# A change to a kernel

A Trainium2 kernel in raw Bass. Each change is traced through the code before it is run; then its result is given, and at the end why.

## The inputs

From the reference program:

~~~python
D_MODEL = 1024
BATCH = 1
SEQ = 1024
DEPTH = 2
DEC_BATCH = 8
DEC_SEQ = 8
PAST_LEN = 1024
PAGE_SIZE = 128
HEAD_DIM = 64
BLK = 128
DILATED = ((128, 1), (512, 4), (2048, 16))
N_DIL = len(DILATED)
H_A = D_MODEL // (2 * HEAD_DIM)
D_A = H_A * HEAD_DIM
QKV_A = N_DIL * 3 * D_A
D_B = D_MODEL // 2
GROUP_CH = 16
G_B = D_B // GROUP_CH
N_STATE = 64
H_C = D_MODEL // HEAD_DIM
KV_C = H_C // 4
WIN_C = 128
D_FF = 4 * D_MODEL
D_PLE = 256
N_AB = (DEPTH + 1) // 2
N_C = DEPTH // 2
RMS_EPS = 1e-6
NEG_INF = -1e30
kernel_name = 'hybrid_dilated_s5_sinkswa_decoder_step'
~~~

The reference program's inputs, by name, type and shape:

~~~text
x_prompt: float32 [1, 1024, 1024]
x_sample: float32 [8, 8, 1024]
cache_a1_kv: float32 [1, 8, 2, 128, 8, 64]
cache_a2_kv: float32 [1, 8, 2, 512, 8, 64]
cache_a3_kv: float32 [1, 8, 2, 1024, 8, 64]
state_b_re: float32 [1, 8, 32, 64]
state_b_im: float32 [1, 8, 32, 64]
cache_c_kv: float32 [1, 8, 2, 128, 4, 64]
p_prompt: float32 [2, 1, 1024, 256]
p_sample: float32 [2, 8, 8, 256]
w_in_ab: float32 [1, 1024, 5120]
w_out_ab: float32 [1, 1024, 1024]
ssm_a_re: float32 [1, 32, 64]
ssm_a_im: float32 [1, 32, 64]
ssm_log_dt: float32 [1, 32]
ssm_b_re: float32 [1, 32, 64, 16]
ssm_b_im: float32 [1, 32, 64, 16]
ssm_c_re: float32 [1, 32, 16, 64]
ssm_c_im: float32 [1, 32, 16, 64]
ssm_d: float32 [1, 512]
w_glu: float32 [1, 512, 512]
b_glu: float32 [1, 512]
w_in_c: float32 [1, 1024, 1536]
sinks_c: float32 [1, 16]
w_out_c: float32 [1, 1024, 1024]
g_pre_mix: float32 [2, 1024]
g_post_mix: float32 [2, 1024]
g_pre_ffn: float32 [2, 1024]
g_post_ffn: float32 [2, 1024]
g_ple: float32 [2, 1024]
w_ff1: float32 [2, 1024, 4096]
w_ff2: float32 [2, 4096, 1024]
w_ple: float32 [2, 256, 1024]
w_ple_gate: float32 [2, 1024, 1024]
~~~

## The kernel

This version passes the check below. Parts that the changes do not touch are left out, as marked.

~~~python
from contextlib import ExitStack, contextmanager
import concourse.bass as bass
from concourse import mybir
from concourse.alu_op_type import AluOpType as ALU
F32 = mybir.dt.float32
F32R = mybir.dt.float32r
ACT = mybir.ActivationFunctionType
AX = mybir.AxisListType.X
P = 128
D_MODEL = 1024
KC = D_MODEL // P
HEAD_DIM = 64
N_STATE = 64
H_A = 8
H_C = 16
NB, NS = 8, 8
SAMPLE = NB * NS
SEQ = 1024
# ... lines 19 to 29 left out
ROW = 528
GAINS = ("pre_mix", "post_mix", "pre_ffn", "post_ffn", "ple")
SK = 128 + 3 * SAMPLE + 512 + 512
# ... lines 33 to 52 left out
class Count:
    def __init__(self, sem):
        self.sem, self.base, self.extra = sem, 0, 0
    @property
    def at(self):
        return self.base + self.extra
    def add(self, n=1):
        self.extra += n
        return self.at
@contextmanager
def turns(eng, n, per):
# ... lines 64 to 68 left out
    for c, k in per.items():
        assert c.extra == k, (c.sem, c.extra, k)
        c.base, c.extra = start[c] + n * k, 0
def build(nc, a):
    x_keep = nc.dram_tensor("x_keep", (P, KC, T), F32).ap()
    og = nc.dram_tensor("og", (3, SEQ, ROW), F32).ap()
# ... lines 75 to 84 left out
    mix = nc.dram_tensor("mix", (SEQ, 512), F32).ap()
    ys_turn = nc.dram_tensor("ys_turn", (NB, NS * 512), F32).ap()
    with ExitStack() as ctx:
        def region(name, cols, *stages):
            made = []
            for stage in stages:
                with ExitStack() as s:
                    for n, c, dt in stage:
                        made.append(s.enter_context(nc.sbuf_tensor(n, [P, c], dt)))
                    assert sum(c for _, c, _ in stage) <= cols, (name, stage)
            whole = ctx.enter_context(nc.sbuf_tensor(name, [P, cols], F32))
            return whole, *made
        def sb(name, cols, dt=F32):
            return ctx.enter_context(nc.sbuf_tensor(name, [P, cols], dt))
        def sem(name):
            return ctx.enter_context(nc.semaphore(name))
        w_raw = sb("w_raw", SLOT)
        w_hi = [sb(f"w_hi{i}", SLOT, F32R) for i in range(2)]
        w_lo = [sb(f"w_lo{i}", SLOT, F32R) for i in range(2)]
        ident, mean, mask, param = sb("ident", P), sb("mean", P), sb("mask", 3 * P), sb("param", N_PARAM)
# ... lines 105 to 118 stand in the diff
             ("sx", 4 * ST * NB, F32)],
            [("ktc_sb", 2048, F32), ("cm_sb", NB * SKC, F32), ("vc_in", 2048, F32)])
        (_, hid_hi0, hid_hi1, hid_lo0, hid_lo1, gate_hi, xd, v_sb, sc, ep, bc, bb, _, xt012, mix_in, ca, ub,
         kc_sb, vc_sb, qc_st, on_c) = region(
# ... lines 123 to 126 left out
            [("v_sb", 9 * 512, F32), ("sc", N_VEC * ST, F32), ("ep", 5 * 9 * ST, F32),
             ("bc", 4 * ST * 16 + 32, F32), ("bb", 2 * ST * 16, F32)],
            [("e2", 9 * 512 + 1296, F32), ("xt012", 3 * 1024, F32)],
            [("mix_in", 4096, F32)],
# ... lines 131 to 151 stand in the diff
        kt_sb = (kt_sb0, kt_sb1)
        psum = ctx.enter_context(nc.psum_tensor("psum", [P, 8, 512], F32))
        raw_in, hi_made, split, slot_done = sem("raw_in"), sem("hi_made"), sem("split"), sem("slot_done")
        full, free = sem("full"), (sem("free0"), sem("free1"))
        const_in = sem("const_in")
        x_half, x_in, x_out, x_made = sem("x_half"), sem("x_in"), sem("x_out"), sem("x_made")
        sq_made, sq_used, sums_read, inv_made = sem("sq_made"), sem("sq_used"), sem("sums_read"), sem("inv_made")
        tail_mm, tail_sq, tail_out, sig_made, kc_used, rst_mm = (
            sem(n) for n in ("tail_mm", "tail_sq", "tail_out", "sig_made", "kc_used", "rst_mm"))
        part_made, part_added, whole_sum = sem("part_made"), sem("part_added"), sem("whole_sum")
        scaled, hi_act, lo_made = sem("scaled"), sem("hi_act"), sem("lo_made")
        dve_own, act_own = sem("dve_own"), sem("act_own")
        q_ready, s_mm, s_masked, max_made, exp_made = (sem(n) for n in ("q_ready", "s_mm", "s_masked", "max_made", "exp_made"))
        pt_mm, pt_taken, pv_mm, o_made, o_out = (sem(n) for n in ("pt_mm", "pt_taken", "pv_mm", "o_made", "o_out"))
        turned, zeroed = sem("turned"), sem("zeroed")
        ss_max, vec_arg = sem("ss_max"), sem("vec_arg")
        out_done, kept, v_out, v_turned = sem("out_done"), sem("kept"), sem("v_out"), sem("v_turned")
        sx_in, vs_in, kv_used, mask_in = sem("sx_in"), sem("vs_in"), sem("kv_used"), sem("mask_in")
        ktc_in, cm_in, vc_here = sem("ktc_in"), sem("cm_in"), sem("vc_here")
        d_spread, us_spread = sem("d_spread"), sem("us_spread")
        k_in, v_in = (sem("k_in0"), sem("k_in1")), (sem("v_in0"), sem("v_in1"))
        qb_made, ss_mm, ss_masked, ss_exp, ss_norm = (sem(n) for n in ("qb_made", "ss_mm", "ss_masked", "ss_exp", "ss_norm"))
        st_mm, st_taken, spv_mm, spv_taken = (sem(n) for n in ("st_mm", "st_taken", "spv_mm", "spv_taken"))
        ssm_in, vec_act, u_out, ca_made, bt_made, bt_mm, b_evict, k_mm, k_evict, k_made, t_made, ca_parked, b_parked, k_parked, t_parked = (
            sem(n) for n in ("ssm_in", "vec_act", "u_out", "ca_made", "bt_made", "bt_mm", "b_evict", "k_mm", "k_evict",
                             "k_made", "t_made", "ca_parked", "b_parked", "k_parked", "t_parked"))
        kz_in, ub_in, bm_in, ubs_in, t_in, h0_in, d_in, ca_in, ys_out, ys_in = (
            sem(n) for n in ("kz_in", "ub_in", "bm_in", "ubs_in", "t_in", "h0_in", "d_in", "ca_in", "ys_out", "ys_in"))
        ut_mm, ut_act, ut_dve, v_mm, v_taken, ys_mm, ys_taken, hp_made, y_mm, y_taken, turn_mm, state_out = (
            sem(n) for n in ("ut_mm", "ut_act", "ut_dve", "v_mm", "v_taken", "ys_mm", "ys_taken", "hp_made", "y_mm",
# ... lines 182 to 189 stand in the diff
        HH, HL = tiles(h_hi, KC), tiles(h_lo, KC)
        GH, XDL, PLE = tiles(gate_hi, KC), tiles(xd_late, KC), tiles(ple, KC)
        SQ, SQ2 = tiles(tmp, 6), tiles(sq2, 2)
        rs2, sq7 = sq2[:, 0:T], sq2[:, T:2 * T]
        HIDH, HIDL = [tiles(t, 2) for t in hid_hi], [tiles(t, 2) for t in hid_lo]
        ZB, ZH, ZL = tiles(zb_, 4), tiles(z_hi, 4), tiles(z_lo, 4)
        CAE, CA = (t[:, :].rearrange("p (c j k n) -> p c j k n", c=2, j=ST, k=9) for t in (ca_e, ca))
        BT = bt[:, :].rearrange("p (c j k) -> p c j k", c=2, j=ST)
        KP = bt[:, :].rearrange("p (j h k) -> p j h k", j=ST, h=2)
        BB = bb[:, :].rearrange("p (c j n) -> p c j n", c=2, j=ST)
        TE, TT = (t[:, :].rearrange("p (c j b) -> p c j b", c=2, j=ST) for t in (t_e, t_tab))
        BM = b_mat[:, :].rearrange("p (c j k) -> p c j k", c=2, j=ST)
        DM = tiles(d_mat, 32)
        UB, UBS, YT = (t[:, :].rearrange("p (s f) -> p s f", s=L_BLK) for t in (ub, ubs, ub))
        UT, H0 = tiles(ut, 32), h0[:, :].rearrange("p (c j n) -> p c j n", c=2, j=ST)
        HV = hv[:, :].rearrange("p (c j n) -> p c j n", c=2, j=ST)
        V_CHUNKS = [(8 * z + j, n) for z in range(2) for j, n in ((0, 3), (3, 3), (6, 2))]
        V, VC, KCT = tiles(v_sb, 9), tiles(vc_sb, 9), tiles(kc_sb, 2)
        G = param[:, 0:80].rearrange("p (l k c) -> p l k c", l=2, k=5)
        QST, QCST = tiles(q_st, 8), tiles(qc_st, 16)
# ... lines 210 to 212 left out
        def prompt_cols(g, i):
            if g == 0:
                return lambda x: x[:, :, bass.ds(SAMPLE + i * P, P)]
            if g == 1:
                return lambda x: x[:, :, bass.ds(SAMPLE + i[1] * 512 + i[0], P, 4)]
            return lambda x: x[:, :, bass.ds(SAMPLE + i, P, 8)]
        def key_cols(g, i, nk):
            if nk == 1:
                return prompt_cols(g, i)
            if g == 0:
                return lambda x: x[:, :, bass.ds(SAMPLE - P + i * P, 2 * P)]
# ... lines 224 to 244 left out
        class Units:
            def __init__(self):
                self.full, self.done, self.free = Count(full), Count(slot_done), (Count(free[0]), Count(free[1]))
            def wait(self, eng, last):
                c = self.done if last else self.full
                eng.wait_ge(c.sem, c.add())
# ... lines 251 to 259 left out
            def per(self, *slots):
# ... lines 261 to 268 left out
        def _(sp):
            spl, stored, units = Count(split), Count(out_done), Units()
            made, oout, keeps = Count(o_made), Count(o_out), Count(kept)
# ... lines 272 to 287 left out
            def store(dst, src):
                sp.dma_start(dst, src).then_inc(out_done, 16)
# ... lines 290 to 302 left out
            def load_keys(n, b):
                sp.dma_start(kt_sb[b][:, :], a["kt_seen"][bass.ds(n, 1), :, :].rearrange("n p c -> p (n c)")).then_inc(k_in[b], 16)
# ... lines 305 to 309 left out
            def load_mask(z):
                c = slice(P, P + 3 * SAMPLE) if z else slice(0, SK)
                sp.dma_start(sm_sb[:, c], a["smask"][z, :, c]).then_inc(mask_in, 16)
# ... lines 313 to 316 left out
            for g in range(3):
# ... lines 318 to 337 left out
                if g == 0:
                    sp.wait_ge(ca_made, 1)
                    sp.dma_start(s5_ca, ca_e[:, :]).then_inc(ca_parked, 16)
                    sp.wait_ge(b_evict, 8)
                    sp.dma_start(s5_b, bm_e[:, :]).then_inc(b_parked, 16)
                    sp.wait_ge(k_made, 1)
                    sp.dma_start(s5_k[:, :, 7 * 16:15 * 16], bt[0:16, :].rearrange("p (g k) -> p g k", g=32)).then_inc(k_parked, 16)
                    feed_to(first + 7)
                    sp.wait_ge(t_made, 1)
                    sp.dma_start(s5_t, t_e[:, :]).then_inc(t_parked, 16)
                elif g == 1:
# ... lines 349 to 369 left out
                def tile(i, nk, before, after, g=g):
                    sp.wait_ge(o_made, made.add())
                    row = og[g]
                    if g == 0:
                        sp.dma_start(row[bass.ds(i * P, P), :], o_st[:, 0:ROW]).then_inc(o_out, 16)
                        oout.add(16)
                    elif g == 1:
# ... lines 377 to 391 stand in the diff
                            load_mask(0)
                        elif t >= 4 and t < 6:
                            load_values(0, 0, (t - 4,))
                sp.wait_ge(out_done, stored.at)
            sp.wait_ge(kept, keeps.at)
            sp.wait_ge(pv_mm, N_A_STEPS)
            sp.dma_start(tiles(qs, 3).rearrange("p g (j t) -> p g j t", j=4), qk_keep[:, :, 0:4, :]).then_inc(sx_in, 16)
            sp.dma_start(tiles(ks_new, 3).rearrange("p g (j t) -> p g j t", j=4),
                         qk_keep[:, :, 4:8, :]).then_inc(sx_in, 16)
            sp.dma_start(vs_new[0:SAMPLE, :], v_keep.rearrange("t g c -> t (g c)")).then_inc(vs_in, 16)
            used, smm, masked = Count(kv_used), Count(ss_mm), Count(ss_masked)
# ... lines 403 to 406 left out
                    load_keys(z * 2 + b, b)
                sp.wait_ge(ss_masked, masked.add())
                load_mask(z)
            def next_values(z):
# ... lines 411 to 427 stand in the diff
                    next_keys(z + 2)
                if z < 3:
                    next_values(z + 1)
# ... lines 431 to 438 stand in the diff
            sp.wait_ge(us_spread, 16 * L_BLK)
            sp.dma_start(ubs[0:NB, :], us_turn).then_inc(ubs_in, 16)
# ... lines 441 to 448 stand in the diff
            sp.wait_ge(ys_taken, 8)
            sp.dma_start(ys_turn, ubs[0:NB, :]).then_inc(ys_out, 16)
            sp.wait_ge(ys_out, 16)
            sp.dma_start(ys[0:SAMPLE, :], ys_turn.rearrange("n (s c) -> (n s) c", s=NS)).then_inc(ys_in, 16)
            sp.wait_ge(state_out, 1)
            store(a["st_s"], st_o[:, 2 * ST:])
            store(a["st_p"], st_o[:, 0:2 * ST])
            sp.wait_ge(y_mm, 4)
            sp.dma_start(mix_in[:, :].rearrange("p (t c) -> p t c", t=8), mix.rearrange("(t p) c -> p t c", p=P)).then_inc(mix_back, 16)
            sp.wait_ge(out_done, stored.at)
            for layer in range(2):
# ... lines 460 to 472 left out
                def copy_batch(n, layer=layer):
                    s = bass.ds(n, 1)
# ... lines 475 to 504 left out
                if layer == 0:
# ... lines 506 to 522 left out
                    sp.wait_ge(o_made, made.add(8))
# ... lines 524 to 532 left out
            sp.wait_ge(o_out, oout.at)
            sp.wait_ge(kept, keeps.at)
        @block.gpsimd
        def _(pool):
            def split_slot(slot, high, low):
# ... lines 538 to 540 left out
                pool.tensor_tensor(low[:, :], w_raw[:, :], high[:, :].bitcast(F32), ALU.subtract).then_inc(split, 1)
# ... lines 542 to 558 left out
        def _(pe):
# ... lines 560 to 698 left out
            def attend(g, heads, keys, vals):
# ... lines 700 to 765 left out
                per = {n_q: steps, n_mask: steps, n_exp: steps, n_ptt: steps, n_pv: steps, n_o: 1}
# ... lines 767 to 1034 left out
        def _(act):
            u, squ, lo, scl, tails, rd = Units(), Count(sq_used), Count(lo_made), Count(scaled), Count(tail_mm), Count(sums_read)
            xm, own = Count(x_made), Count(act_own)
            n_s, n_max, n_ptx, n_pt, n_pv, n_o, n_sc = (Count(s) for s in (s_mm, max_made, pt_mm, pt_mm, pv_mm, o_made, w_dif))
            n_turn, n_out = Count(turned), Count(o_out)
# ... lines 1040 to 1042 left out
            def log_of(dst, src):
                act.activation(dst, src, ACT.Ln, bias=param[:, C_EPS:C_EPS + 1]).then_inc(sums_read, 1)
                rd.add()
            def inverse_root(dst):
                act.wait_ge(sums_read, rd.at)
                act.activation(dst, dst, ACT.Exp, scale=-0.5).then_inc(inv_made, 1)
# ... lines 1049 to 1059 left out
            parts, wholes, squr = Count(part_added), Count(whole_sum), Count(sq_used)
            def high(dst, src, ready, n):
                act.wait_ge(ready, n)
                act.activation(dst, src, ACT.Copy).then_inc(hi_act, 1)
# ... lines 1064 to 1067 left out
            def take(dst, m, last, func=ACT.Copy, **kw):
                u.wait(act, last)
                act.activation(chunked(dst), UNIT[m % 2], func, **kw).then_inc(free[m % 2], 1)
# ... lines 1071 to 1082 left out
            def attend(g, heads):
                steps = heads // 2
                staged = QST if heads == H_A else QCST
                def stage(i, k):
                    late(s_mm, n_s.add() - steps)
                    for par in range(2):
                        rows = 64 * (par if heads == H_A else (k // 2) % 2)
                        q = prompt_cols(g, i)(XA[:, k:k + 1, :])[64 * par:64 * par + 64]
                        mm = act.activation(staged[rows:rows + 64, 2 * k + par:2 * k + par + 1, :], q, ACT.Copy,
                                            scale=HEAD_DIM ** -0.5)
                    mm.then_inc(q_ready, 1)
                def tile(i, nk, before, after):
                    if not before:
                        for k in range(steps):
                            stage(i, k)
                    def exps(k):
                        act.wait_ge(max_made, n_max.add())
                        late(pt_mm, n_ptx.add() - 2)
                        for hh in range(2):
                            h = 2 * k + hh
                            o = (k % 2) * 512 + hh * 256
                            mm = act.activation(pr[:, o:o + nk * P], sm[:, o:o + nk * P], ACT.Exp, bias=stat[:, h:h + 1],
                                                accum_out=stat[:, 16 + h:17 + h])
                        mm.then_inc(exp_made, 1)
                    def turned_out(k, nk):
                        act.wait_ge(pt_mm, n_pt.add())
                        late(pv_mm, n_pv.add() - 2)
                        o = (k % 2) * 512
# ... lines 1111 to 1116 stand in the diff
                    for k in range(steps):
                        if k >= 2:
                            turned_out(k - 2, nk)
                        elif before:
                            turned_out(steps - 2 + k, before[1])
# ... lines 1122 to 1127 stand in the diff
                        act.wait_ge(w_dif, n_sc.add())
                        act.activation(stat[:, 48:64], stat[:, 32:48], ACT.Exp).then_inc(w_exp, 1)
                    if after:
                        stage(after[0], steps - 1)
                    else:
                        turned_out(steps - 2, nk)
# ... lines 1134 to 1142 stand in the diff
            act.wait_ge(ssm_in, 32)
            act.activation(vec(V_DT), vec(V_DT), ACT.Exp).then_inc(vec_act, 1)
            for kc in range(KC):
                act.wait_ge(*((x_half, 16) if kc < 4 else (x_in, 16)))
# ... lines 1147 to 1149 left out
            log_of(chunked(rs[:, :]), UNIT[0])
            inverse_root(rs[:, :])
            norm_highs()
            act.wait_ge(vec_arg, 1)
            act.activation(vec(V_R), vec(V_X), ACT.Exp)
# ... lines 1155 to 1157 left out
            for k in range(1, 9):
                mm = act.activation(RP[:, :, k], vec(V_X), ACT.Exp, scale=float(k))
# ... lines 1160 to 1163 left out
            for g in range(3):
# ... lines 1165 to 1171 left out
                if g == 0:
                    for r in range(8):
                        act.wait_ge(bt_mm, r + 1)
                        act.activation(bm_e[:, 512 * r:512 * r + 512], psum[:, 6 + r % 2, :], ACT.Copy).then_inc(b_evict, 1)
# ... lines 1176 to 1181 left out
                attend(g, H_A)
            smx, stm, kvu = Count(ss_max), Count(st_mm), Count(kv_used)
            PT = tiles(sp_t, 12)
            def pair_exp():
                act.wait_ge(ss_max, smx.add())
                act.activation(s_sb[:, :], s_sb[:, :], ACT.Exp, bias=sstat[:, 0:1], accum_out=sstat[:, 1:2]).then_inc(ss_exp, 1)
# ... lines 1188 to 1194 left out
            for z in range(4):
                pair_probs_turned()
                if z < 3:
                    pair_exp()
# ... lines 1199 to 1211 stand in the diff
            act.wait_ge(ut_mm, 9)
            act.activation(UT[:, :, N_BLK:], psum[:, 4, 0:32 * NB].rearrange("p (g b) -> p g b", g=32), ACT.Copy).then_inc(ut_act, 1)
            act.wait_ge(zeroed, 2)
            for i, (j0, n) in enumerate(V_CHUNKS):
# ... lines 1216 to 1226 left out
            for z in range(2):
# ... lines 1228 to 1232 left out
                if z == 0:
# ... lines 1234 to 1237 left out
                    own.add()
                for r in (2 * z, 2 * z + 1):
# ... lines 1240 to 1242 left out
                    own.add()
                    high(ZH[:, r, :], ZB[:, r, :], act_own, own.at)
# ... lines 1245 to 1263 left out
            for layer in range(2):
                if layer == 1:
                    act.wait_ge(rst_mm, 1)
                    act.activation(rst[:, :], psum[:, 6, 0:72].rearrange("p (t k) -> p t k", k=8)[:, :, 0], ACT.Copy).then_inc(act_own, 1)
                    act.wait_ge(act_own, own.add())
# ... lines 1269 to 1307 left out
                def tail_taken(c):
                    kc, cols = cut(c * KC)
                    if c == 0:
                        act.wait_ge(part_added, parts.at)
# ... lines 1312 to 1413 left out
        def _(dve):
            u, lo, hi, own = Units(), Count(lo_made), Count(hi_act), Count(dve_own)
# ... lines 1416 to 1418 left out
            n_s, n_exp, n_pv, n_out, n_we, n_turn = (Count(s) for s in (s_mm, exp_made, pv_mm, o_out, w_exp, turned))
            def step(ins):
                ins.then_inc(dve_own, 1)
                dve.wait_ge(dve_own, own.add())
# ... lines 1423 to 1427 left out
            def low(dst, src, high_):
                dve.wait_ge(hi_act, hi.add())
                dve.tensor_tensor(dst, src, high_.bitcast(F32), ALU.subtract).then_inc(lo_made, 1)
# ... lines 1431 to 1434 left out
            def add_part(half, squares=TMP):
                dve.wait_ge(part_made, pm.add())
                dve.tensor_tensor(rs[:, :], rs[:, :], squares[:, half, :], ALU.add).then_inc(part_added, 1)
                dve.wait_ge(part_added, pa.add())
            def add_squares():
                dve.wait_ge(part_made, pm.add())
                dve.tensor_tensor(rs[:, :], rs[:, :], sq7, ALU.add).then_inc(part_added, 1)
# ... lines 1442 to 1456 left out
            def low_scaled(dst, layer, kind, kc, cols, high_):
                dve.wait_ge(hi_act, hi.add())
                dve.scalar_tensor_tensor(dst[:, kc, cols], XA[:, kc, cols], G[:, layer, kind, kc:kc + 1], high_[:, kc, cols].bitcast(F32),
                                         ALU.mult, ALU.subtract).then_inc(lo_made, 1)
                lo.add()
            def residual(layer, kind, X, high_, low_, tail):
# ... lines 1463 to 1466 left out
                def scale(i):
# ... lines 1468 to 1476 left out
                    dve.scalar_tensor_tensor(XA[:, kc, cols], XA[:, kc, cols], G[:, layer, kind, kc:kc + 1], rs[:, cols],
                                             ALU.mult, ALU.mult).then_inc(dve_own, 1)
                    own.add()
                def add_old(i, scaled_since):
                    c, kc, cols = cut(i)
                    dve.wait_ge(dve_own, own.at - scaled_since)
# ... lines 1483 to 1499 left out
            xmd = Count(x_made)
            def attend(g, heads):
                steps = heads // 2
                def sums_done(last):
                    sums = stat[:, 16:16 + heads]
                    if heads == H_C:
                        dve.wait_ge(w_exp, n_we.add())
                        step(dve.tensor_tensor(sums, sums, stat[:, 48:64], ALU.add))
# ... lines 1508 to 1521 stand in the diff
                        dst = on_c[:, :]
# ... lines 1523 to 1528 stand in the diff
                def tile(i, nk, before, after):
                    for k in range(steps):
                        dve.wait_ge(s_mm, n_s.add())
                        done = n_exp.at
                        late(exp_made, n_exp.add() - 2)
                        out = sm[:, (k % 2) * 512:(k % 2) * 512 + 512].rearrange("p (h c) -> p h c", h=2)[:, :, 0:nk * P]
                        m = mask[:, 2 * P:3 * P] if g == 2 else mask[:, 2 * P - nk * P:2 * P]
                        dve.tensor_tensor(out, psum[:, k % 2, :].rearrange("p (h c) -> p h c", h=2)[:, :, 0:nk * P],
                                          m.unsqueeze(1).broadcast_to([P, 2, nk * P]), ALU.add).then_inc(s_masked, 1)
                        if k == 0 and before:
                            sums_done(done)
                        dve.wait_ge(s_masked, n_mk.add())
                        red = dve.tensor_reduce(stat[:, 2 * k:2 * k + 2], out, AX, ALU.max, negate=True)
                        if heads == H_C:
                            step(red)
                            red = dve.tensor_tensor(stat[:, 2 * k:2 * k + 2], stat[:, 2 * k:2 * k + 2],
                                                    nsink[:, 2 * k:2 * k + 2], ALU.min)
# ... lines 1546 to 1551 stand in the diff
                        dve.wait_ge(max_made, n_s.at)
                        dve.tensor_tensor(stat[:, 32:48], param[:, C_SINK:C_SINK + 16], stat[:, 0:16], ALU.add).then_inc(w_dif, 1)
# ... lines 1554 to 1570 stand in the diff
                step(dve.tensor_tensor(vec(out), vec(x), vec(y), op))
            def vs(out, x, s1, op0, s2=None, op1=None):
                step(dve.tensor_scalar(vec(out), vec(x), s1, s2, op0, op1) if op1 else
                     dve.tensor_scalar(vec(out), vec(x), s1, None, op0))
            def tt(out, x, y, op):
                step(dve.tensor_tensor(out, x, y, op))
# ... lines 1577 to 1584 left out
            step(dve.scalar_tensor_tensor(vec(V_K), vec(V_T1), -6.28125, vec(V_TH), ALU.mult, ALU.add))
            step(dve.scalar_tensor_tensor(vec(V_K), vec(V_T1), -1.9353071795864769e-3, vec(V_K), ALU.mult, ALU.add))
            vs(V_COS, V_K, 1.5707963267948966, ALU.add)
            vs(V_T1, V_COS, PI, ALU.is_gt)
            step(dve.scalar_tensor_tensor(vec(V_COS), vec(V_T1), -6.283185307179586, vec(V_COS), ALU.mult, ALU.add))
            vs(V_COS, V_COS, -PI, ALU.max, PI, ALU.min)
            dve.tensor_scalar(vec(V_K), vec(V_K), -PI, PI, ALU.max, ALU.min).then_inc(vec_arg, 1)
            step(dve.memset(rs[:, :], 0.0))
# ... lines 1593 to 1674 left out
            dve.scalar_tensor_tensor(ca_e[:, 2304:4608], flat[0], -1.0, flat[1], ALU.mult, ALU.subtract).then_inc(ca_made, 1)
# ... lines 1676 to 1686 left out
            for r in range(4):
                dve.wait_ge(k_mm, r + 1)
                for h in range(2):
                    ins = dve.tensor_copy(KP[0:16, 4 * r:4 * r + 4, h, :], psum[0:16, 6 + h, :].rearrange("p (k n) -> p k n", k=4))
                    ins.then_inc(k_evict, 1)
# ... lines 1692 to 1700 left out
            for k in range(7):
                n = 1 << k
                ins = powers(n, k + 3, TE[:, 0, :, 0:n], TE[:, 1, :, 0:n], TE[:, 0, :, n:2 * n], TE[:, 1, :, n:2 * n], X3)
                if k < 6:
                    step(ins)
                else:
                    ins.then_inc(t_made, 1)
# ... lines 1708 to 1714 left out
            QSF, QB = qs[:, :].rearrange("p (g j t) -> p g j t", g=3, j=4), qb[:, :].rearrange("p (g b j c) -> p g b j c", g=3, b=2, j=4)
# ... lines 1716 to 1718 left out
            OAS = tiles(oas, 4)
            def pair_queries(z):
                late(ss_mm, 2 * z)
                for b in range(2):
                    for par in range(2):
                        rows = slice(64 * par, 64 * par + 64)
                        out = QB[rows][:, :, b, :, 16 * b + 8 * par:16 * b + 8 * par + 8]
                        ins = dve.tensor_scalar(out, QSF[rows, :, :, bass.ds(z * 16 + b * 8, 8)], HEAD_DIM ** -0.5, None, ALU.mult)
                    ins.then_inc(qb_made, 1)
            def pair_softmax():
# ... lines 1729 to 1732 left out
                dve.tensor_tensor(s_sb[:, 0:320], psum[:, 0, 0:320], sm_sb[:, 0:320], ALU.add)
                dve.tensor_tensor(s_sb[:, 320:SK].rearrange("p (b c) -> p b c", b=2), psum[:, 1:3, :],
                                  sm_sb[:, 320:SK].rearrange("p (b c) -> p b c", b=2), ALU.add).then_inc(ss_masked, 1)
                dve.wait_ge(ss_masked, smk.add())
                dve.tensor_reduce(sstat[:, 0:1], s_sb[:, :], AX, ALU.max, negate=True).then_inc(ss_max, 1)
                dve.wait_ge(ss_exp, sse.add())
                step(dve.reciprocal(sstat[:, 2:3], sstat[:, 1:2]))
                dve.tensor_scalar(s_sb[:, :], s_sb[:, :], sstat[:, 2:3], None, ALU.mult).then_inc(ss_norm, 1)
            def pair_taken(z):
                dve.wait_ge(spv_mm, spv.add())
                for par in range(2):
                    rows = slice(64 * par, 64 * par + 64)
                    for b in range(2):
                        at = 16 * b + 8 * par
                        src = psum[rows, 6, 256 + b * P:256 + b * P + P].rearrange("p (j c) -> p j c", j=4)[:, :, at:at + 8]
                        ins = copy(OAS[rows, :, z * 16 + b * 8:z * 16 + b * 8 + 8], src)
                        if not (par and b):
                            step(ins)
                ins.then_inc(spv_taken, 1)
# ... lines 1752 to 1790 stand in the diff
                dve.tensor_copy(UT[:, 4 * r:4 * r + 4, 0:N_BLK], psum[:, r % 4, :].rearrange("p (g b) -> p g b", g=4)).then_inc(ut_dve, 1)
            dve.memset(HV[:, :, :, 0:1], 0.0).then_inc(zeroed, 1)
            R1, R2, R3, R4 = (rx[:, 1024 * k:1024 * k + 1024].rearrange("p (j b) -> p j b", j=8) for k in range(4))
            dve.wait_ge(t_in, 16)
            for z in range(2):
# ... lines 1796 to 1800 left out
                tt(R2, vi, ti, ALU.mult)
                tt(R3, R1, R2, ALU.add)
                dve.tensor_tensor(R1, vi, tr, ALU.mult)
                tt(R2, vr, ti, ALU.mult)
                tt(R4, R1, R2, ALU.subtract)
                for j in range(8):
                    r = s5k[:, 8 * z + j:8 * z + j + 1].broadcast_to([P, N_BLK])
                    dve.tensor_tensor_scan(R1[:, j, :], r, R3[:, j, :], 0.0, ALU.mult, ALU.add)
                    ins = dve.tensor_tensor_scan(R2[:, j, :], r, R4[:, j, :], 0.0, ALU.mult, ALU.add)
                step(ins)
                dve.tensor_tensor(R3, R1, tr, ALU.mult)
                tt(R4, R2, ti, ALU.mult)
                tt(vr, R3, R4, ALU.subtract)
                dve.tensor_tensor(R3, R1, ti, ALU.mult)
                tt(R4, R2, tr, ALU.mult)
# ... lines 1816 to 1818 left out
            SX = [sx[:, 128 * k:128 * k + 128].rearrange("p (j n) -> p j n", j=ST) for k in range(4)]
            ar, ai = (s5k[:, ST * k:ST * k + ST].unsqueeze(2).broadcast_to([P, ST, NB]) for k in (1, 2))
            STS = st_o[:, 2 * ST:].rearrange("p (c j n) -> p c j n", c=2, j=ST)
# ... lines 1822 to 1829 left out
            dve.tensor_copy(st_o[:, 0:2 * ST].rearrange("p (c j) -> p c j", c=2), HV[:, :, :, N_BLK]).then_inc(state_out, 1)
# ... lines 1831 to 1837 left out
            def mixed_pair(k):
                for t in (2 * k, 2 * k + 1):
                    cols = slice(SAMPLE + t * P, SAMPLE + t * P + P)
                    dve.wait_ge(mix_high, t + 1)
                    dve.tensor_tensor(HL[:, 0:4, cols], psum[:, 6 + t % 2, :].rearrange("p (k c) -> p k c", c=P),
                                      HH[:, 0:4, cols].bitcast(F32), ALU.subtract).then_inc(mix_low, 1)
# ... lines 1844 to 1852 left out
            for layer in range(2):
                if layer == 1:
# ... lines 1855 to 1857 left out
                    for m in range(8):
                        u.wait(dve, m % 2 == 1)
                        dve.tensor_tensor(chunked(XA[:, m, :]), UNIT[m % 2], chunked(rs[:, :]), ALU.mult).then_inc(free[m % 2], 1)
# ... lines 1861 to 1863 left out
                    for m in range(2):
                        u.wait(dve, m == 1)
                        dve.tensor_tensor(chunked(KCT[:, m, :]), UNIT[m], chunked(rs[:, :]), ALU.mult).then_inc(free[m], 1)
# ... lines 1867 to 1875 left out
                    for j in range(2):
                        for o in range(2):
                            for par in range(2):
# ... lines 1879 to 1881 left out
                                ins = dve.tensor_scalar(out.rearrange("p n y q -> p y n q"), src.rearrange("p y (n q) -> p y n q", n=NB),
# ... lines 1883 to 1885 left out
                    ins.then_inc(qb_made, 1)
                    dve.wait_ge(cm_in, 16)
                    for half in range(2):
# ... lines 1889 to 1898 left out
                        dve.tensor_tensor(S4, S4, at(24).unsqueeze(2).broadcast_to([P, 4, SKC]), ALU.mult).then_inc(ss_norm, 1)
# ... lines 1900 to 1902 left out
                    for j in range(2):
                        for o in range(2):
                            for par in range(2):
                                src = O[64 * o:64 * o + 64, :, j * 64 + o * 32 + par * 8:j * 64 + o * 32 + 32]
                                for y in range(2):
                                    ins = dve.tensor_copy(
# ... lines 1909 to 1912 left out
                    ins.then_inc(spv_taken, 1)
# ... lines 1914 to 1981 left out
def _layouts(i):
# ... lines 1983 to 2056 left out
    h0 = [states(f(k)[0].transpose(1, 2, 0)) for k in ("state_b_re", "state_b_im")]
# ... lines 2058 to 2125 left out
~~~

## The check

Each version is built for the chip and then run in the instruction-level simulator with its race detector on. The run must end, and the outputs must be finite and agree with the reference within bounds. A version can fail by a data race, a semaphore race, a deadlock, NaN or inf, wrong values, a read of memory that it has not written, or a refusal by the build. The simulator fills memory that was never written with NaN and refuses most reads of bytes that still belong to an earlier tile.

## Change 1, to the kernel above

~~~diff
--- before.py
+++ after.py
@@ -105,14 +105,14 @@
         oas = sb("oas", 4 * SAMPLE)
         nsink = sb("nsink", 17)
         s5k = sb("s5k", 3 * ST)
-        (_, tmp, rs, sq2, rst, side_lo, _, side_hi, q_st, sm, pr, pt, o_st, stat, vs_new, ks_new, sstat, og_in, c_w, ca_e, t_e, xt3, t_tab, h0, st_o, sx,
+        (_, tmp, rs, sq2, rst, side_lo, _, side_hi, q_st, sm, pr, pt, o_st, stat, og_a, c_w, vs_new, ks_new, sstat, ca_e, t_e, xt3, t_tab, h0, st_o, sx,
          ktc_sb, cm_sb, vc_in) = region(
             "region_e", 5680,
             [("tmp", 2 * T, F32), ("rs", T, F32), ("sq2", 2 * T, F32), ("rst", 9, F32)],
             [("side_lo", 2 * T, F32R), ("e0", T, F32), ("side_hi", 2 * T, F32R)],
             [("q_st", 1024, F32), ("sm", 1024, F32), ("pr", 1024, F32), ("pt", 1024, F32),
-             ("o_st", ROW, F32), ("stat", 128, F32)],
-            [("vs_new", 3 * 512, F32), ("ks_new", 12 * SAMPLE, F32), ("sstat", 16, F32), ("og_in", 2 * 3 * ROW, F32), ("c_w", 128, F32)],
+             ("o_st", ROW, F32), ("stat", 128, F32), ("og_a", 512, F32), ("c_w", 128, F32)],
+            [("vs_new", 3 * 512, F32), ("ks_new", 12 * SAMPLE, F32), ("sstat", 16, F32)],
             [("ca_e", 2 * ST * 9 * 16, F32)],
             [("t_e", 2 * ST * N_BLK, F32), ("xt3", 1024, F32)],
             [("t_tab", 2 * ST * N_BLK, F32), ("h0", 2 * ST * NB, F32), ("st_o", 2 * ST + 2 * ST * NB, F32),
@@ -131,21 +131,21 @@
             [("ca", 2 * ST * 9 * 16, F32), ("ub", L_BLK * 512, F32)],
             [("kc_sb", 2 * T, F32), ("vc_sb", 9 * 256, F32), ("qc_st", 2048, F32), ("on_c", 1024, F32)])
         hid_hi, hid_lo = (hid_hi0, hid_hi1), (hid_lo0, hid_lo1)
-        (xa, z_lo, z_hi, sp_t, qb, qs, so, c_acc, bt, _, x12, _, bm_e, d_mat, _, b_mat,
+        (xa, z_lo, z_hi, sp_t, qb, qs, so, bt, _, x12, _, bm_e, d_mat, _, b_mat,
          cs_s, cs_t, ocs, cstat) = region(
             "xa", KC * T,
             [("z_lo", 4 * T, F32R), ("z_hi", 4 * T, F32R)],
-            [("sp_t", 12 * P, F32), ("qb", 768, F32), ("qs", 12 * SAMPLE, F32), ("so", 256, F32), ("c_acc", 1024, F32)],
+            [("sp_t", 12 * P, F32), ("qb", 768, F32), ("qs", 12 * SAMPLE, F32), ("so", 256, F32)],
             [("bt", 4096, F32), ("e3", 32, F32), ("x12", 2 * 2304, F32)],
             [("e4", 4128, F32), ("bm_e", 4096, F32)],
             [("d_mat", 4096, F32), ("e6", 512, F32), ("b_mat", 4096, F32)],
             [("cs_s", NB * SKC, F32), ("cs_t", 2048, F32), ("ocs", 512, F32), ("cstat", 64, F32)])
-        (_, h_hi, h_lo, xd_late, ple, kt_sb0, kt_sb1, va, s_sb, sm_sb, hv, ut, rx, ys, ubs, _, zb_) = region(
+        (_, h_hi, h_lo, xd_late, ple, kt_sb0, kt_sb1, va, s_sb, sm_sb, og_b, hv, ut, rx, ys, ubs, _, zb_) = region(
             "region_bc", 2 * KC * T,
             [("h_hi", KC * T, F32R), ("h_lo", KC * T, F32R)],
             [("xd_late", KC * T, F32), ("ple", KC * T, F32)],
             [("kt_sb0", 4 * sum(SEEN), F32), ("kt_sb1", 4 * sum(SEEN), F32), ("va", 9 * 512, F32), ("s_sb", SK, F32),
-             ("sm_sb", SK, F32)],
+             ("sm_sb", SK, F32), ("og_b", 512, F32)],
             [("hv", 2 * ST * S5_COLS, F32), ("ut", 32 * (N_BLK + NB), F32), ("rx", 4 * 1024, F32), ("ys", 512, F32),
              ("ubs", L_BLK * 512, F32)],
             [("e5", 12 * T, F32), ("zb", 4 * T, F32)])
@@ -182,8 +182,7 @@
                              "y_taken", "turn_mm", "state_out"))
         w_dif, w_exp, comb_made, so_made, mix_back, mix_high, mix_low = (
             sem(n) for n in ("w_dif", "w_exp", "comb_made", "so_made", "mix_back", "mix_high", "mix_low"))
-        mix_out = (sem("mix_out0"), sem("mix_out1"))
-        og_loaded = (sem("og_loaded0"), sem("og_loaded1"))
+        mix_out, og_loaded = sem("mix_out"), sem("og_loaded")
         def tiles(t, n):
             return t[:, :].rearrange("p (n c) -> p n c", n=n)
         XA, XD, TMP = tiles(xa, KC), tiles(xd, KC), tiles(tmp, 2)
@@ -377,15 +376,23 @@
                         dst = row.rearrange("(h n r) c -> h r n c", h=2, r=4)[i[1], bass.ds(i[0], 1), :, :]
                         sp.dma_start(dst.rearrange("r n c -> (r n) c"), o_st[:, 0:ROW]).then_inc(o_out, 16)
                         oout.add(16)
-                    else:
-                        dst = row.rearrange("(n r) c -> r n c", r=8)[bass.ds(i, 1), :, :]
-                        sp.dma_start(dst.rearrange("r n c -> (r n) c"), o_st[:, 0:ROW]).then_inc(o_out, 16)
-                        oout.add(16)
                 if g < 2:
                     over_tiles(sp, g, {made: 1, oout: 16}, tile)
                 else:
+                    older = og[0:2].rearrange("g (n r) c -> r n g c", r=8)
+                    def load_older(t):
+                        sp.dma_start(og_a[:, :], older[t, :, 0, 0:512]).then_inc(og_loaded, 16)
+                        sp.dma_start(og_b[:, :], older[t, :, 1, 0:512]).then_inc(og_loaded, 16)
+                        sp.dma_start(c_w[:, 64:96].rearrange("p (g c) -> p g c", g=2), older[t, :, :, 512:528]).then_inc(og_loaded, 16)
+                    sp.wait_ge(o_out, oout.at)
+                    load_older(0)
+                    made.add(8)
                     for t in range(8):
-                        tile(t, 1, None, None)
+                        sp.wait_ge(comb_made, t + 1)
+                        sp.dma_start(mix.rearrange("(n r) c -> r n c", r=8)[t], og_a[:, :]).then_inc(mix_out, 16)
+                        sp.wait_ge(mix_out, 16 * (t + 1))
+                        if t < 7:
+                            load_older(t + 1)
                         if t in (0, 2):
                             load_keys(t // 2, t // 2)
                         elif t == 3:
@@ -411,17 +418,6 @@
                 for b in range(2):
                     sp.wait_ge(kv_used, used.add())
                     load_values(z * 2 + b, b)
-            def load_outputs(t):
-                sp.dma_start(tiles(og_in, 2)[:, t % 2, :].rearrange("p (g c) -> p g c", g=3),
-                             og[:, P * t:P * t + P, :].rearrange("g p c -> p g c")).then_inc(og_loaded[t % 2], 16)
-            def mixed(t):
-                sp.wait_ge(comb_made, t + 1)
-                sp.dma_start(mix[P * t:P * t + P, :], c_acc[:, t % 2 * 512:t % 2 * 512 + 512]).then_inc(mix_out[t % 2], 16)
-                if t < 6:
-                    load_outputs(t + 2)
-            sp.wait_ge(o_out, oout.at)
-            load_outputs(0)
-            load_outputs(1)
             next_keys(1)
             for z in range(4):
                 if z < 2:
@@ -431,8 +427,6 @@
                 else:
                     sp.wait_ge(b_parked, 16)
                     sp.dma_start(b_mat[:, :], s5_b).then_inc(bm_in, 16)
-                mixed(2 * z)
-                mixed(2 * z + 1)
             sp.wait_ge(ca_parked, 16)
             sp.wait_ge(kv_used, 8)
             sp.wait_ge(ss_norm, 4)
@@ -441,8 +435,6 @@
             sp.dma_start(t_tab[:, :], s5_t).then_inc(t_in, 16)
             sp.dma_start(h0[:, :], a["h0"]).then_inc(h0_in, 16)
             sp.wait_ge(spv_taken, 4)
-            sp.wait_ge(mix_out[0], 64)
-            sp.wait_ge(mix_out[1], 64)
             sp.wait_ge(d_spread, 16 * L_BLK)
             sp.dma_start(d_mat[:, :], s5_d.rearrange("p g k -> p (g k)")).then_inc(d_in, 16)
             sp.dma_start(ca[:, :], s5_ca).then_inc(ca_in, 16)
@@ -1111,6 +1103,9 @@
                         act.activation(pt[:, o:o + 512].rearrange("p (h c) -> p h c", h=2)[:, :, 0:nk * P],
                                        psum[:, 2 + k % 2, :].rearrange("p (h c) -> p h c", h=2)[:, :, 0:nk * P],
                                        ACT.Copy).then_inc(pt_taken, 1)
+                    def weights_exp():
+                        act.wait_ge(w_dif, n_sc.add())
+                        act.activation(c_w[:, 32:56], c_w[:, 8:32], ACT.Exp).then_inc(w_exp, 1)
                     def outputs_high(i):
                         high(HH[:, :, bass.ds(i * P + SAMPLE, P)],
                              psum[:, 6:8, :].rearrange("p b (k c) -> p (b k) c", c=P), turned, n_turn.add())
@@ -1122,6 +1117,8 @@
                         exps(k)
                         if k == 4 and before and heads == H_C:
                             outputs_high(before[0])
+                        if k == 3 and before and g == 2:
+                            weights_exp()
                         if k and after:
                             stage(after[0], k - 1)
                     if heads == H_C:
@@ -1134,9 +1131,13 @@
                         turned_out(steps - 1, nk)
                         if heads == H_C:
                             outputs_high(i)
+                        elif g == 2:
+                            weights_exp()
                 per = {n_s: steps, n_max: steps, n_ptx: steps, n_pt: steps, n_pv: steps}
                 if heads == H_C:
                     per |= {n_sc: 1, n_turn: 1}
+                elif g == 2:
+                    per[n_sc] = 1
                 over_tiles(act, g, per, tile)
             def vec(v):
                 return sc[:, v * ST:(v + 1) * ST]
@@ -1199,13 +1200,7 @@
                 def outputs_out():
                     act.wait_ge(kv_used, kvu.add(2))
                     act.activation(so[:, :], psum[:, 6, 0:256], ACT.Copy).then_inc(so_made, 1)
-                if z < 3:
-                    outputs_out()
-                for b in range(2):
-                    act.wait_ge(w_dif, n_sc.add())
-                    act.activation(c_w[:, b * 64 + 32:b * 64 + 56], c_w[:, b * 64 + 8:b * 64 + 32], ACT.Exp).then_inc(w_exp, 1)
-                if z == 3:
-                    outputs_out()
+                outputs_out()
             for r in range(0, 8, 2):
                 act.wait_ge(ut_mm, r + 1)
                 act.activation(UT[:, 4 * r:4 * r + 4, 0:N_BLK], psum[:, r % 4, :].rearrange("p (g b) -> p g b", g=4), ACT.Copy).then_inc(ut_act, 1)
@@ -1508,14 +1503,17 @@
                     else:
                         dve.wait_ge(exp_made, last)
                         late(o_out, n_out.at)
-                        dve.tensor_copy(o_st[:, 512:520], sums)
-                        dve.tensor_copy(o_st[:, 520:528], stat[:, 0:8])
+                        dst = c_w[:, 96:112] if g == 2 else o_st[:, 512:528]
+                        dve.tensor_copy(dst[:, 0:8], sums)
+                        dve.tensor_copy(dst[:, 8:16], stat[:, 0:8])
                     step(dve.reciprocal(stat[:, 64:64 + heads], sums))
                 def outputs():
                     dve.wait_ge(pv_mm, n_pv.add(steps))
                     inv = stat[:, 64:64 + heads].unsqueeze(2).broadcast_to([P, heads, HEAD_DIM])
                     if heads == H_A:
-                        dst, n = o_st[:, 0:512], n_out.add(16)
+                        dst = o_st[:, 0:512]
+                        if g < 2:
+                            n_out.add(16)
                     else:
                         late(turned, n_turn.at)
                         n_turn.add()
@@ -1523,6 +1521,28 @@
                     dve.tensor_tensor(dst.rearrange("p (h d) -> p h d", h=heads),
                                       psum[:, 4:4 + heads // 8, :].rearrange("p b (h d) -> p (b h) d", h=8), inv, ALU.mult)\
                         .then_inc(o_made, 1)
+                IN = c_w[:, 64:112].rearrange("p (g c) -> p g c", g=3)
+                W = c_w[:, 0:64]
+                E = W[:, 32:56].rearrange("p (g h) -> p g h", g=3)
+                D = W[:, 8:32].rearrange("p (g h) -> p g h", g=3)
+                parts = [x[:, 0:512].rearrange("p (h d) -> p h d", h=8) for x in (og_a, og_b, o_st)]
+                def weights():
+                    dve.wait_ge(og_loaded, n_old.add(48))
+                    tt(W[:, 0:8], IN[:, 0, 8:16], IN[:, 1, 8:16], ALU.min)
+                    tt(W[:, 0:8], W[:, 0:8], IN[:, 2, 8:16], ALU.min)
+                    dve.tensor_tensor(D, W[:, 0:8].unsqueeze(1).broadcast_to([P, 3, 8]), IN[:, :, 8:16], ALU.subtract).then_inc(w_dif, 1)
+                def combine():
+                    dve.wait_ge(w_exp, n_we.add())
+                    tt(E, E, IN[:, :, 0:8], ALU.mult)
+                    tt(W[:, 0:8], E[:, 0], E[:, 1], ALU.add)
+                    tt(W[:, 0:8], W[:, 0:8], E[:, 2], ALU.add)
+                    step(dve.reciprocal(W[:, 56:64], W[:, 0:8]))
+                    tt(D, E, W[:, 56:64].unsqueeze(1).broadcast_to([P, 3, 8]), ALU.mult)
+                    for n in range(3):
+                        ins = dve.tensor_tensor(parts[n], parts[n], D[:, n].unsqueeze(2).broadcast_to([P, 8, HEAD_DIM]), ALU.mult)
+                    step(ins)
+                    tt(parts[1], parts[0], parts[1], ALU.add)
+                    dve.tensor_tensor(parts[0], parts[1], parts[2], ALU.add).then_inc(comb_made, 1)
                 def outputs_low(i):
                     low(HL[:, :, bass.ds(i * P + SAMPLE, P)], psum[:, 6:8, :].rearrange("p b (k c) -> p (b k) c", c=P),
                         HH[:, :, bass.ds(i * P + SAMPLE, P)])
@@ -1546,6 +1566,10 @@
                         red.then_inc(max_made, 1)
                         if k == 2 and before:
                             outputs()
+                            if g == 2:
+                                weights()
+                        if k == 3 and before and g == 2:
+                            combine()
                         if k == 5 and before:
                             outputs_low(before[0])
                     if heads == H_C:
@@ -1554,17 +1578,22 @@
                     if not after:
                         sums_done(n_exp.at)
                         outputs()
+                        if g == 2:
+                            weights()
+                            combine()
                         if heads == H_C:
                             outputs_low(i)
                 per = {n_s: steps, n_exp: steps, n_mk: steps, n_pv: steps}
-                if heads == H_A:
+                if heads == H_A and g < 2:
                     per[n_out] = 16
+                elif heads == H_A:
+                    per |= {n_old: 48, n_we: 1}
                 else:
                     per |= {own: steps + 2, n_we: 1, n_turn: 1, hi: 1, lo: 1}
                 if heads == H_A:
-                    per[own] = 1
+                    per[own] = 10 if g == 2 else 1
                 over_tiles(dve, g, per, tile)
-            n_mk = Count(s_masked)
+            n_mk, n_old = Count(s_masked), Count(og_loaded)
             def vec(v, n=1):
                 return sc[:, v * ST:(v + n) * ST]
             def vv(out, x, y, op):
@@ -1752,39 +1781,11 @@
             pair_queries(0)
             pair_softmax()
             pair_queries(1)
-            def combine(t):
-                b = t % 2
-                IN = og_in[:, b * 3 * ROW:(b + 1) * 3 * ROW].rearrange("p (g c) -> p g c", g=3)
-                W = c_w[:, b * 64:b * 64 + 64]
-                acc = c_acc[:, b * 512:b * 512 + 512].rearrange("p (h d) -> p h d", h=8)
-                og_o = [IN[:, g, 0:512].rearrange("p (h d) -> p h d", h=8) for g in range(3)]
-                dve.wait_ge(og_loaded[b], 16 * (t // 2 + 1))
-                nm, ls = IN[:, :, 520:528], IN[:, :, 512:520]
-                tt(W[:, 0:8], nm[:, 0], nm[:, 1], ALU.min)
-                tt(W[:, 0:8], W[:, 0:8], nm[:, 2], ALU.min)
-                E = W[:, 32:56].rearrange("p (g h) -> p g h", g=3)
-                D = W[:, 8:32].rearrange("p (g h) -> p g h", g=3)
-                dve.tensor_tensor(D, W[:, 0:8].unsqueeze(1).broadcast_to([P, 3, 8]), nm, ALU.subtract).then_inc(w_dif, 1)
-                dve.wait_ge(w_exp, n_we.add())
-                tt(E, E, ls, ALU.mult)
-                tt(W[:, 0:8], E[:, 0], E[:, 1], ALU.add)
-                tt(W[:, 0:8], W[:, 0:8], E[:, 2], ALU.add)
-                step(dve.reciprocal(W[:, 56:64], W[:, 0:8]))
-                tt(D, E, W[:, 56:64].unsqueeze(1).broadcast_to([P, 3, 8]), ALU.mult)
-                for g in range(3):
-                    ins = dve.tensor_tensor(og_o[g], og_o[g], D[:, g].unsqueeze(2).broadcast_to([P, 8, HEAD_DIM]), ALU.mult)
-                step(ins)
-                step(dve.tensor_tensor(og_o[1], og_o[0], og_o[1], ALU.add))
-                if t >= 2:
-                    dve.wait_ge(mix_out[b], 16 * (t // 2))
-                dve.tensor_tensor(acc, og_o[1], og_o[2], ALU.add).then_inc(comb_made, 1)
             for z in range(4):
                 if z < 3:
                     pair_softmax()
                 if z < 2:
                     pair_queries(z + 2)
-                combine(2 * z)
-                combine(2 * z + 1)
                 pair_taken(z)
             for r in range(1, 8, 2):
                 dve.wait_ge(ut_mm, r + 1)
~~~

### Trace

1. The diff, in order.
   - `region_e`: `og_in` goes; `og_a` (512) and `c_w` (128) now follow `stat` in the attention stage.
   - `xa`: `c_acc` goes. `region_bc`: `og_b` (512) follows `sm_sb`.
   - `mix_out` and `og_loaded` become single semaphores.
   - SP: the g=2 store to `og` goes. `load_older` and the `mix` store enter the eight-tile loop, while `load_outputs`, `mixed` and the two late `mix_out` waits go.
   - ACT: `weights_exp` enters `attend` at g=2, and `outputs_out()` becomes unconditional in the pair loop.
   - DVE: `weights` and `combine` enter `attend`, the sums of g=2 go to `c_w[:, 96:112]`, the `per` counts change, and the old `combine(t)` goes.

2. Layout of `region_e`. `q_st`, `sm`, `pr`, `pt` take 0..4096, `o_st` ends at 4624, `stat` at 4752, `og_a` at 5264 and `c_w` at 5392, under 5680. Stage four keeps the old offsets: `vs_new` 0..1536, `ks_new` to 2304, `sstat` to 2320. Do the later loads of `vs_new` and `ks_new` hit `og_a` or `c_w`? They end far below 4752, so no. `sq2` and `xt3` do overlap `og_a`, but they belong to the norm and to the S5 tables. SP waits `t_made` in its g=0 part, and its first `og_a` load comes only after the g=0 and g=1 outputs are stored.

3. `og_b` lies in `region_bc`, which the `h_hi`/`h_lo` stage shares. `SEEN` is left out, so the exact offset is not printed. If each batch sees 1152 keys, as its nine value tiles suggest, `og_b` is at 16512..17024, inside `h_lo`, and the stage fits 17472. Can the first load overwrite `h_lo` while PE projects g=2? The load follows `sp.wait_ge(o_out, oout.at)`, which alone proves only that g=0 and g=1 were stored. SP's lines for each g before its tile function, which handle the weight feed and the kept q/k/v traffic, are left out. If they wait for the g=2 queries and keys as well as the values, projection has ended. The printed lines neither show that wait nor show its absence, so this stays a residual risk. Later loads follow `comb_made`, which needs tile 0's attention and hence the whole projection.

4. Does the DRAM data exist and match? g=0 writes token rows `i*P`, and g=1 writes rows `(h n r)`. SP waits 16 stores × 16 = 256 on `o_out` before `older` is read. Tile t of g=2 uses columns `SAMPLE + i` with step 8, so its row n is token 8n+t. `older[t]` under `(n r) -> r n` picks the same tokens, and so does `mix.rearrange("(n r) c -> r n c", r=8)[t]`. Shapes are [128,512] twice and [128,2,16] for the sums. The third plane of `og` has no remaining printed reader.

5. `og_loaded`. Three DMAs give 48 per tile. DVE waits `n_old.add(48)`: 48 for tile 0, 192 for tile 3, 384 for tile 7. The Trainium skill (DMA page) warns that two DMAs in flight on one semaphore can fill an intermediate count. Here the wait is for the full sum of the three, and tile t+1's loads are issued only after `comb_made` t+1, which follows DVE's wait for tile t. No foreign increment can meet it.

6. Buffer reuse. At t=0 SP waits `comb_made` 1, stores `og_a`, waits `mix_out` 16, then loads tile 1. At t=3 the numbers are 4 and 64; at t=7 they are 8 and 128, with no load. The last DVE instruction, which increments `comb_made`, reads `parts[1]` and `parts[2]` and writes `og_a`, so `og_a` and `og_b` are free when reloaded. `c_w[:, 64:96]` was last read by `tt(E, E, IN[:, :, 0:8], ...)`, earlier on the same queue. Meanwhile DVE may write 96:112 for the next tile: disjoint bytes.

7. First reads of `c_w`. IN plane 2 comes from `dst[:, 0:8]` and `dst[:, 8:16]`, and the stepped reciprocal follows both copies. The Trainium skill (VectorE page) says that a same-engine read after write needs a semaphore or an intervening op. That step supplies a later DVE completion. Planes 0 and 1 come from the awaited DMA. D occupies 8:32, E 32:56, the reciprocal 56:64, and ACT writes 32:56 before DVE reads E, under `w_exp`. `o_st` is written by `outputs()`, and several stepped operations pass before `combine` scales it.

8. Is `o_st` overwritten too early? The first g=2 `sums_done` still does `late(o_out, n_out.at)` with 256, so the last g=1 store has left. After that no DMA reads `o_st`. The next tile's `outputs()` follows the previous `combine` on the same in-order queue, with the stepped reciprocal of `sums_done` between. That closes it.

9. Deadlock between ACT and DVE? A middle tile runs k=0..3. DVE does `sums_done` at k=0, then `outputs` and `weights` at k=2 (which releases `w_dif`), then the k=3 maximum, then `combine`. ACT does `exps(3)` on that maximum, then `weights_exp`. The maximum precedes the `w_exp` wait, so there is no cycle. `weights` can stall on SP, whose load of tile t needs only comb t-1. In the last tile both engines take the tail path after `turned_out(steps - 1, nk)`. `w_dif` and `w_exp` each rise eight times, as before.

10. Do the `turns` asserts hold? `own` for g=2: reciprocal 1, two `tt` in `weights`, and in `combine` E, two sums, reciprocal, D, the scaling step and one add, which is 7. The total is 10, as `per[own] = 10`. `n_old` 48 and `n_we` 1 match one call each, and ACT's `n_sc` 1 matches. `n_out` no longer moves at g=2 and is absent from `per`. SP's `made.add(8)` matches the eight `o_made` increments, so the layer 1 wait keeps its number. `tt` and `n_old` are bound before any call.

11. Arithmetic. `stat[:, 0:8]` holds negated maxima. Their minimum minus each gives max_g minus the global maximum, at most 0, so Exp is bounded. E times sums over the total weights outputs already normalised by `inv`, so the merge is exact in form.

12. Removed waits. `d_mat` waited on `mix_out` because `c_acc` overlapped it; `c_acc` is gone, and `spv_taken` 4 still guards the rest. `t_tab` covers 0..4096 and `h0` 4096..4352, and SP has already passed `comb_made` 8. `kv_used` 8 and `ss_norm` 4 cover `vs_new`, `ks_new` and `sstat`. `sx` overlaps `og_a`, but DVE writes it after `t_in`, issued after the last `mix_out`. `ubs` overlaps `og_b`, and SP loads it after `comb_made` 8. `mix_in` reads `mix` after all eight stores were awaited.

13. Forecast: counts, ordering and indices close on the printed lines. The riskiest new access is the first `og_b` load over the `h_hi`/`h_lo` region. It is closed for tiles 1..7 by `sp.wait_ge(comb_made, t + 1)`, and for tile 0 only by SP's unprinted order. A pass is the likelier result, with a data race there as the main alternative.

Verdict before the run: it passes the check (chance of passing: 73 in 100).

### Result

The version passed the check.

## Why change 1 passed

A near version failed with a data race:

~~~text
RaceCondition: Single-core race (core 0)
WRITE(vc_in) without proper synchronization with prior op READ(stat) which is DVE instruction #1437, but this WRITE is only synchronized with DVE instructions through #1436. The current op is SDMA packets on HWDGE queue of SP (qSPDynamicHW) engines 0,1,2,3,4,5,6,7,8,9,10,11,12,13,14,15 (#273 on engine 0).
Prior Instruction I-18695 : DVE TensorTensor wait:S[w_exp]>=16 out=[dt.float32@stat_set+16:[[128, 128], [1, 16]]] in=[dt.float32@stat_set+16:[[128, 128], [1, 16]], dt.float32@stat_set+48:[[128, 128], [1, 16]]] op=AluOpType.add  update:S[dve_own]++1
[cut]
~~~

From that version to this one:

~~~diff
--- before.py
+++ after.py
@@ -387,4 +387,5 @@
                     sp.wait_ge(o_out, oout.at)
                     load_older(0)
+                    made.add(8)
                     for t in range(8):
                         sp.wait_ge(comb_made, t + 1)
~~~

The easiest break was in bookkeeping. The old g=2 loop called `tile(t, 1, None, None)`, and its `made.add()` advanced SP's `o_made` count eight times. The new loop waits on `comb_made` instead, while DVE still increments `o_made` in `outputs()`. `made.add(8)` makes good those eight.

Later, for the layer-1 tiles, SP runs `sp.wait_ge(o_made, made.add(8))`. With the line the target is 8+8+8+8 = 32, the last layer-1 tile. Without it the target is 24, already reached when g=2 ends, so the wait orders nothing in layer 1.

The message shows that effect: SP's DMA writes `vc_in`, which shares `region_e` with `stat`, while the DVE add on `stat` waiting for `w_exp>=16` is not ordered before it. Sixteen is eight g=2 increments plus eight from layer 1, so this is the last layer-1 tile's `sums_done`. The 32nd `o_made` comes from `outputs()`, which follows that add and its `step` wait, so count 32 covers the read. The `vc_in` load itself is left out; that it follows this wait is likely.

The deciding rule, that a wait which alone guards overlaid bytes must name a count reached after the last access to them, comes from code and message. The kernel before the change was protected by the eight `tile` calls.

The trace in hindsight. Step 10 decided it: "SP's `made.add(8)` matches the eight `o_made` increments, so the layer 1 wait keeps its number." It gave the count correctly but did not say which bytes depend on it, namely `vc_in` over `stat`. Step 3 rested on left-out SP lines and a guessed `SEEN`; its doubt about tile 0's load of `og_b` is settled by the pass for the simulator, not for the chip. Step 13 ranked that load above the count that the near version broke. The recounts agree: ten `own` steps, 256 on `o_out`, 384 on `og_loaded`, `c_w` ending at 5392."}

To carry over. When a change replaces a loop that also advanced a cumulative semaphore count, check that the count is still advanced by every increment the producer keeps making, and follow it to the later wait that guards an overlaid buffer.
